# A change to a kernel

A Trainium2 kernel in raw Bass. Each change is traced through the code before it is run; then its result is given, and at the end why.

## The inputs

From the reference program:

~~~python
D_MODEL = 1024
BATCH = 1
SEQ = 256
DEPTH = 2
N_A = DEPTH // 2
N_B = DEPTH - N_A
N_DENSE = (DEPTH + 1) // 2
N_MOE = DEPTH // 2
GLA_HEADS = 4
GLA_DK = D_MODEL // 2 // GLA_HEADS
GLA_DV = D_MODEL // GLA_HEADS
GLA_QK = GLA_HEADS * GLA_DK
GLA_V = GLA_HEADS * GLA_DV
GLA_GATE_RANK = 16
GLA_GATE_NORM = 16.0
GLA_CHUNK = 64
GLA_IN = 2 * GLA_QK + GLA_V + GLA_GATE_RANK + GLA_V
SB_HEADS = 8
SB_HEAD_DIM = D_MODEL // SB_HEADS
SB_BLOCK = 128
FFN_DIM = 2816
N_EXPERTS = 8
TOP_K = 2
EXPERT_DIM = 3584
RMS_EPS = 1e-6
CTX_LEN = 256
GRID_W = 64
N_EVEN = (DEPTH + 1) // 2
N_ODD = DEPTH // 2
A_GROUPS = 4
A_GROUP_DIM = 128
A_WIDTH = A_GROUPS * A_GROUP_DIM
A_CHUNK = 128
B_HEADS = 4
B_HEAD_DIM = 128
B_WIDTH = B_HEADS * B_HEAD_DIM
B_CONV = 3
GDN_CHUNK = 64
AB_SPLITS = (A_WIDTH, 2 * A_WIDTH, 2 * A_WIDTH + 3 * B_WIDTH, 2 * A_WIDTH + 4 * B_WIDTH,
             2 * A_WIDTH + 4 * B_WIDTH + 2 * B_HEADS)
AB_IN = 2 * A_WIDTH + 4 * B_WIDTH + 4 * B_HEADS
C_HEADS = 8
def setup_inputs(seed=0):
    out = dict(first_inputs(seed))
    for name, value in second_inputs(seed + 1).items():
        if name != "x":
            out[name + "_2"] = value
    return out
def setup_inputs(seed=0):
    import zlib
    import numpy as np
    out = dict(_drawn_inputs(seed))
    spreads = {}
    factors = {'ada_b_2': 2.747,
     'norm1_g_2': 4.412,
     'norm2_g_2': 3.21,
     'a_ln_g_2': 8.0,
     'a_ln_b_2': 24.552,
     'b_norm_g_2': 8.0,
     'mla_q_norm_g_2': 8.0,
     'mla_kv_norm_g_2': 8.0,
     'final_g_2': 8.034}
    for name, (base, spread) in spreads.items():
        noise = np.random.default_rng([zlib.crc32(name.encode()), seed]).standard_normal(out[name].shape)
        drawn = base * np.exp(spread * noise) if base else spread * noise
        out[name] = __import__('jax').numpy.asarray(drawn.astype(out[name].dtype))
    for name, factor in factors.items():
        out[name] = (out[name] * factor).astype(out[name].dtype)
    return out
~~~

## The kernel

This version passes the check below. Parts that the changes do not touch are left out, as marked.

~~~python
from contextlib import ExitStack
import numpy as np
import concourse.bass as bass
from concourse import mybir
F32 = mybir.dt.float32
U32 = mybir.dt.uint32
ALU = mybir.AluOpType
ACT = mybir.ActivationFunctionType
AXX = mybir.AxisListType.X
P = 128
D = 1024
KT = D // P
# ... lines 13 to 18 left out
SBH = 8
# ... lines 20 to 26 left out
GH = 4
# ... lines 28 to 35 left out
class Done:
    def __init__(self, sem, chain):
        self.sem, self.n, self.chain = sem, 0, chain
    def by(self, ins):
        ins.then_inc(self.sem, 1)
        self.n += 1
        self.chain[-1][self] = self.n
        return self.n
def build(nc, stream, params, where, out):
# ... lines 45 to 47 left out
    with ExitStack() as ctx:
# ... lines 49 to 61 left out
        ps = ctx.enter_context(nc.psum_tensor("ps", [P, 8, 512], F32))
# ... lines 63 to 67 left out
        chain = [{}]
        tile_used = Done(sem("tile_used"), chain)
        pe_done = Done(sem("pe_done"), chain)
        act_done = Done(sem("act_done"), chain)
        dve_done = Done(sem("dve_done"), chain)
        pool_done = Done(sem("pool_done"), chain)
# ... lines 74 to 90 left out
        def c(name, a=0, b=None):
            off, n = where[name]
            return par[:, off + a:off + (n if b is None else b)]
        cur = [0]
        def reset(at=0):
# ... lines 96 to 107 left out
        block = ctx.enter_context(nc.Block())
        @block.sync
        def _(sp):
            first = where["first"]
            sp.dma_start(par[:, 0:first], params[:, 0:first]).then_inc(params_in, 16)
            for t in range(RING):
                sp.dma_start(ring[:, t, :], stream[t]).then_inc(landed[t], 16)
            sp.dma_start(par[:, first:width], params[:, first:width]).then_inc(rest_in, 16)
# ... lines 116 to 165 left out
        def norm_T_steps(x, outs, tok0, scratch, bank0=0, at=0, keep=False):
            for t in range(TT):
                @block.scalar
                def _(act):
                    after_all(act)
                    link(act, act_done, nc.scalar.activation(scratch[:, t, :], x[:, t, :], ACT.Square,
                                                             accum_out=small[:, at + t:at + t + 1]))
            yield
            @block.vector
            def _(dve):
                dve.wait_ge(act_done.sem, act_done.n)
                link(dve, dve_done, nc.vector.tensor_scalar(small[:, at + 2:at + 4], small[:, at:at + 2], 1.0 / D, EPS,
                                                            ALU.mult, ALU.add))
            @block.gpsimd
            def _(pool):
                pool.wait_ge(dve_done.sem, dve_done.n)
                inverse_root(pool, small[:, at + 4:at + 6], small[:, at + 2:at + 4])
            yield
            for t in range(TT):
                @block.vector
                def _(dve):
                    dve.wait_ge(pool_done.sem, pool_done.n)
                    o, i_ = (scratch[:, t, :], x[:, t, :]) if keep else (scratch[:, t, 0:P], ident)
# ... lines 189 to 204 left out
                for q in range(2):
                    b = bank0 + (2 * t + q) % 3
                    @(block.vector, block.scalar)[q]
                    def _(eng):
                        eng.wait_ge(pe_done.sem, pe_done.n - 1 + q)
                        for dst, gain, shift in outs:
                            for j in range(4):
                                k = 4 * q + j
                                o, i_ = dst[:, k, tok0 + t * P:tok0 + t * P + P], ps[:, b, j * P:j * P + P]
# ... lines 214 to 233 left out
            def _(pe):
                after_all(pe)
        SQUARES, SPREADS, ROOTS = 128, 136, 140
        def wait_marks(eng, marks):
            for d, n in marks:
                eng.wait_ge(d.sem, n)
# ... lines 240 to 250 left out
        def out_stage(src, ktiles, ntt, x, outs_of, diag, gate=None, hidden_ready=None, kept=None, last_rows=None,
# ... lines 252 to 256 left out
            if gate:
                layer, which, streams, rows, scr = gate
# ... lines 259 to 261 left out
            def products(n, t, first):
# ... lines 263 to 265 left out
                def _(pe):
                    wait_marks(pe, marks)
                    claim(pe, b)
                    for k in range(ktiles):
                        at = first + k // kper
                        if t == 0 and k % kper == 0:
                            pe.wait_ge(landed[at % RING], 16 * (at // RING + 1))
# ... lines 273 to 298 left out
            def add(n, t, summed, rows_known):
# ... lines 300 to 312 left out
                def _(act):
                    act.wait_ge(dve_done.sem, dve_done.n)
                    at = SQUARES + 2 * t + n
# ... lines 316 to 330 left out
                def _(pool):
                    pool.wait_ge(dve_done.sem, dve_done.n)
                    inverse_root(pool, small[:, r:r + 1], small[:, v:v + 1])
            def scale(t):
                r = small[:, ROOTS + t:ROOTS + t + 1]
                @block.vector
                def _(dve):
                    dve.wait_ge(pool_done.sem, pool_done.n)
                    o, i_ = (diag[:, t, :], ident) if kept is None else (kept[:, t, :], x(t))
                    dve_done.by(nc.vector.tensor_scalar(o, i_, r, float(D) ** 0.5, ALU.mult, ALU.mult))
# ... lines 341 to 358 left out
            def fill(t, marks):
                for b, q in zip(turned[t], range(2)):
                    @(block.vector, block.scalar)[q]
                    def _(eng):
                        eng.wait_ge(pe_done.sem, marks[q])
                        for dst, gain, shift in outs_of(t):
                            for j in range(4):
                                k = 4 * q + j
                                o, i_ = dst[:, k, t * P:t * P + P], ps[:, b, j * P:j * P + P]
# ... lines 368 to 383 left out
                    def _(dve):
                        dve.wait_ge(pool_done.sem, pool_done.n)
                        dve_done.by(nc.vector.scalar_tensor_tensor(x(t)[:, cols], x(t)[:, cols], r, last_rows[:, cols],
                                                                   ALU.mult, ALU.mult))
# ... lines 388 to 390 left out
            for n in range(2):
                first = tile_used.n
# ... lines 393 to 414 left out
        def _(act):
            for t in range(TT):
                act.dma_start(h[:, t, :], out["x"][t * P:t * P + P, :]).then_inc(x_in, 16)
        @block.gpsimd
        def _(pool):
            pool_done.by(nc.gpsimd.memset(half_pow, -0.5))
        for eng in (block.tensor, block.scalar, block.vector, block.gpsimd):
            @eng
            def _(e):
                e.wait_ge(params_in, 16)
                e.wait_ge(x_in, 16 * TT)
# ... lines 426 to 428 left out
        def _(dve):
            dve_done.by(nc.vector.memset(cond, 0.0))
        @block.scalar
        def _(act):
            act.wait_ge(dve_done.sem, dve_done.n)
            link(act, act_done, nc.scalar.activation(cond[:, :, 0:2], c("cond").rearrange("p (k n) -> p k n", k=KT),
                                                     ACT.Silu))
# ... lines 436 to 463 left out
                def _(dve):
                    after_all(dve)
                    dve_done.by(nc.vector.tensor_copy(arow[:, n % 2, :], ps[:, 7, 0:256]))
                yield
            @block.tensor
            def _(pe):
                after_all(pe)
                spread(pe, groups - 1)
            @block.vector
            def _(dve):
                after_all(dve)
                dve_done.by(nc.vector.tensor_tensor(ada_flat[:, 0:16 * groups], ps[:, 6, 0:16 * groups],
                                                    c("ada_b", 0, 16 * groups), ALU.add))
# ... lines 477 to 479 left out
            def _(dve):
                after_all(dve)
                link(dve, dve_done, nc.vector.tensor_scalar(small[:, a:b_], small[:, a:b_], 1.0 / n, EPS,
                                                            ALU.mult, ALU.add))
            @block.gpsimd
            def _(pool):
                after_all(pool)
                inverse_root(pool, small[:, a + 16:b_ + 16], small[:, a:b_])
# ... lines 488 to 533 left out
            def _(pool):
                pool_done.by(nc.gpsimd.memset(aT, 0.0))
# ... lines 536 to 545 left out
            def _(dve):
                after_all(dve)
                dve_done.by(nc.vector.tensor_copy(glr[0:16, :], ps[0:16, 0, 0:SEQ]))
# ... lines 549 to 567 left out
            def _(dve):
                after_all(dve)
                dve_done.by(nc.vector.scalar_tensor_tensor(la, ps[:, 1:3, :], 0.0, tmp, ALU.min, ALU.subtract))
# ... lines 571 to 598 left out
            def _(act):
                after_all(act)
                link(act, act_done, nc.scalar.activation(expe, expe, ACT.Exp))
                link(act, act_done, nc.scalar.activation(de, bend, ACT.Exp))
# ... lines 603 to 605 left out
            def _(pe):
                after_all(pe)
# ... lines 608 to 615 left out
            def _(pe):
                after_all(pe)
# ... lines 618 to 734 left out
        def _(pool):
            after_all(pool)
            pool_done.by(nc.gpsimd.tensor_copy(later_cond, cond))
# ... lines 738 to 755 left out
            def _(dve):
                dve.wait_ge(tile_used.sem, tile_used.n)
                rows_copied[n] = dve_done.by(nc.vector.tensor_copy(later_rows[:, n % 2, :], ps[:, 3, 0:256]))
# ... lines 759 to 774 left out
            def _(e):
                e.wait_ge(rest_in, 16 * (1 + TT))
# ... lines 777 to 799 left out
            def _(pe):
                begin(pe, 0)
                wait_marks(pe, ready[0])
                up(pe, 0, [slice(0, P)])
# ... lines 804 to 834 left out
        def _(dve):
            dve_done.by(nc.vector.memset(small[:, 480:496], 0.0))
# ... lines 837 to 868 left out
        def _(pool):
            pool.wait_ge(dve_done.sem, dve_done.n)
            inverse_root(pool, small[:, 166:168], small[:, 164:166])
# ... lines 872 to 894 left out
        kT, qT = take(SBH, SEQ), take(SBH, SEQ)
# ... lines 896 to 904 left out
        def _(act):
            nc.scalar.preload_act_table_set("natural_log_exp_and_others")
# ... lines 907 to 917 left out
            def _(pe):
                weights(pe)
                claim(pe, 0)
                part(pe, 0)
            finish()
            @block.tensor
            def _(pe):
                tile_used.by(part(pe, 1))
# ... lines 926 to 928 left out
            def _(dve):
                dve.wait_ge(tile_used.sem, tile_used.n)
                keys_known[n] = dve_done.by(nc.vector.tensor_copy(of_pair(kT, n), ps[:, 0, :]))
                freed[0] = [(dve_done, dve_done.n)]
# ... lines 933 to 1035 left out
        def _(pe):
            pe.wait_ge(dve_done.sem, dve_done.n)
# ... lines 1038 to 1098 left out
        def _(dve):
            dve_done.by(nc.vector.tensor_tensor(wsel[:, :, 0], top[:, :, 1], top[:, :, 0], ALU.subtract))
        @block.scalar
        def _(act):
            act.wait_ge(dve_done.sem, dve_done.n)
            act_done.by(nc.scalar.activation(wsel[:, :, 1], wsel[:, :, 0], ACT.Exp))
# ... lines 1105 to 1111 left out
        def _(dve):
            dve.wait_ge(pe_done.sem, ranks_summed)
            link(dve, dve_done, nc.vector.tensor_copy(rank_count.rearrange("p t n -> p (t n)"), ps[:, 4, 0:24]))
            dve_done.by(pick_of(dve, 0))
        first_picked = dve_done.n
        @block.vector
        def _(dve):
            link(dve, dve_done, nc.vector.tensor_reduce(over[:, 0:1], rank_count[:, TT, :], AXX, ALU.max))
            dve_done.by(nc.vector.tensor_scalar(flag, over[:, 0:1], float(CAP), None, ALU.is_gt))
# ... lines 1121 to 1222 left out
        def ctx_columns(t, q):
            (_, _), (gain, shift) = first_mod
            for j in range(4):
                k = 4 * q + j
                o, i_ = hT[:, k, t * P:t * P + P], ps[:, 6 + q, j * P:j * P + P]
# ... lines 1228 to 1238 left out
        def _(pe):
# ... lines 1240 to 1242 left out
            for e in range(EXPERTS):
                at = e * per
                pe.wait_ge(moe_tokens, e + 1)
                for s in range(nf if e == 0 else 0):
                    pe.wait_ge(landed[slot(at + s)], wait_of(at + s))
# ... lines 1248 to 1312 left out
        def _(act):
            wait_marks(act, routed)
            for e in range(EXPERTS):
                for s in range(nf):
# ... lines 1317 to 1319 left out
                    if e == 0 and s - 1 in ROWS_AT:
                        n = ROWS_AT.index(s - 1)
                        act.wait_ge(moe_rows, n + 2)
                        nc.scalar.activation(place[:, 4 * n + 2:4 * n + 4, :].rearrange("p e t -> p (e t)"), ps[:, 7, :],
                                             ACT.Copy).then_inc(moe_rows_out, 1)
# ... lines 1325 to 1484 left out
        def two_norms(t):
            gain_row = c("final1")
            taken = {}
            for first in (True, False):
                @block.scalar
                def _(act):
                    q = 1 if first else 0
                    act.wait_ge(pe_done.sem, last_spread[t]) if first else act.wait_ge(dve_done.sem, taken[0])
# ... lines 1493 to 1495 left out
                def _(dve):
                    q = 0 if first else 1
                    dve.wait_ge(pe_done.sem, last_spread[t]) if first else dve.wait_ge(act_done.sem, act_done.n - 1)
# ... lines 1499 to 1520 left out
            def _(pool):
                pool.wait_ge(dve_done.sem, dve_done.n)
                inverse_root(pool, r, v)
            @block.vector
            def _(dve):
                dve.wait_ge(pool_done.sem, pool_done.n)
                dve_done.by(nc.vector.tensor_scalar(lat_diag[:, t, :], ident, r[:, 0:1], float(D) ** 0.5,
                                                    ALU.mult, ALU.mult))
            return dve_done.n
        def lat_columns(t, scaled):
            (gain, shift), _ = first_mod
            marks = []
            for q in range(2):
# ... lines 1534 to 1543 left out
                def _(eng):
                    eng.wait_ge(pe_done.sem, pe_done.n)
                    for j in range(4):
                        k = 4 * q + j
                        o, i_ = hT[:, k, SEQ + t * P:SEQ + t * P + P], ps[:, b, j * P:j * P + P]
# ... lines 1549 to 1556 left out
        def first_units(pe, n, tok):
            w = ring[:, (tile_used.n + n) % RING, :].rearrange("p (k n) -> p k n", k=KT)
            for half in range(2):
                for k in range(KT):
                    last = nc.tensor.matmul(ps[:, 4 + 2 * n + half, tok], w[:, k, half * P:half * P + P], hT[:, k, tok],
# ... lines 1562 to 1594 left out
        qT, kT = take(GH, 512), take(GH, 512)
        kt, vt = take(T4, GH * P), take(T4, GH * P)
        gT = take(GH, 512)
        osum = take(T4, GH * P)
# ... lines 1599 to 1602 left out
        W = GH * P
# ... lines 1604 to 1611 left out
        vecs = lambda x: x.unsqueeze(2).to_broadcast([P, GH, P])
        heads = lambda x: x.rearrange("p (h n) -> p h n", h=GH)
        both = lambda m: m.unsqueeze(1).to_broadcast([P, GH, P])
# ... lines 1615 to 1618 left out
        def marks_here():
            return [(d, n) for d, n in chain[-1].items() if n]
        def others(marks):
            return [(d, n) for d, n in marks if d not in (tile_used, pe_done)]
        def adopt(*lists):
            for marks in lists:
                for d, n in marks:
                    chain[-1][d] = max(chain[-1].get(d, 0), n)
        def leave(*banks):
            for b in banks:
                freed[b] = others(marks_here())
                busy.discard(b)
        def some_bank():
            while not set(range(8)) - busy:
# ... lines 1633 to 1635 left out
            adopt(freed[b])
# ... lines 1637 to 1640 left out
        def tile_products(kind, banks):
            halves = []
            w = None
            for half in range(2):
                while banks[half] in busy:
# ... lines 1646 to 1662 left out
        def evacuated(halves, banks, dsts, func, after=()):
            for mark, b, dst in zip(halves, banks, dsts):
                @block.scalar
                def _(act):
                    wait_marks(act, [mark, *after])
                    act_done.by(nc.scalar.activation(dst, ps[:, b, :], func))
                    freed[b] = [(act_done, act_done.n)]
                busy.discard(b)
        def value_rows(banks):
            while busy & set(banks):
# ... lines 1673 to 1700 left out
            values.extend(marks_here())
        def projections():
# ... lines 1703 to 1709 left out
            units_known.extend(marks_here())
            while not {3, 5} <= set(conv_done):
# ... lines 1712 to 1715 left out
            gates_of.extend(marks_here())
        def conv_steps(n, bank, cb):
            while n not in used:
                yield
            adopt([(tile_used, used[n])])
            kind = n // 2
            tap = lambda j, i: c("conv_qkv")[:, j * 12 + 2 * n + i:j * 12 + 2 * n + i + 1]
            full = [(qT, kT, cb)[kind][:, (2 * n + i) % 4 if kind < 2 else i, :] for i in range(2)]
            @block.scalar
            def _(act):
                after_all(act)
                for i in range(2):
                    act_done.by(nc.scalar.activation(cb[:, i, :], ps[:, bank[i], :], ACT.Copy, scale=tap(1, i)))
# ... lines 1729 to 1741 left out
            def _(act):
                after_all(act)
                for i in range(2):
                    act_done.by(nc.scalar.activation(full[i], cb[:, i, :], ACT.Silu))
# ... lines 1746 to 1748 left out
                def _(act):
                    after_all(act)
                    for i in range(2):
                        act_done.by(nc.scalar.activation(cb[:, i, :], full[i], ACT.Square))
# ... lines 1753 to 1765 left out
                def _(dve):
                    after_all(dve)
                    dve_done.by(nc.vector.tensor_scalar(st, ps[:, bank[0], 0:2 * T4], EPS, None, ALU.add))
                @block.gpsimd
                def _(pool):
                    after_all(pool)
                    inverse_root(pool, st, st)
# ... lines 1773 to 1819 left out
            conv_done[n] = marks_here()
# ... lines 1821 to 1824 left out
        def decay_lane():
# ... lines 1826 to 1836 left out
            def _(dve):
                after_all(dve)
                link(dve, dve_done, nc.vector.tensor_copy(abv.rearrange("p t n -> p (t n)"), ps[:, 2, 0:64]))
                dve_done.by(nc.vector.tensor_tensor(lal, abv[:, :, 0:8], bc8(c("dt_bias")), ALU.add))
# ... lines 1841 to 1885 left out
            def _(dve):
                after_all(dve)
                dve_done.by(nc.vector.scalar_tensor_tensor(bgs, egs, -1.0, beta, ALU.mult, ALU.mult))
            yield
            decays.extend(marks_here())
            leave(2)
        def mixed_rows():
            while not values or 1 not in conv_done:
                yield
            adopt(values, conv_done[1])
# ... lines 1896 to 1915 left out
            def _(dve):
                after_all(dve)
                for t in range(T4):
                    last = nc.vector.scalar_tensor_tensor(vn[:, t, :], vn[:, t, :], small[:, 24 + t:25 + t],
                                                          c("ln_g"), ALU.mult, ALU.mult)
# ... lines 1921 to 1923 left out
            def _(dve):
                for t in range(T4):
                    last = nc.vector.tensor_tensor(vn[:, t, :], vn[:, t, :], c("ln_b"), ALU.add)
                dve_done.by(last)
            yield
            while not units_known:
                yield
            adopt(units_known)
            for g in range(4):
                b = yield from some_bank()
                @block.tensor
                def _(pe):
                    after_all(pe)
                    for t in range(T4):
                        last = nc.tensor.matmul(ps[:, b, t * P:t * P + P], vn[:, t, g * P:g * P + P],
                                                c("ws", g * P, g * P + P), start=True, stop=True)
# ... lines 1940 to 1942 left out
                def _(dve):
                    after_all(dve)
                    bsr = c("bs", g * P, g * P + P).unsqueeze(1).to_broadcast([P, T4, P])
# ... lines 1946 to 1951 left out
            spatial.extend(marks_here())
        side_by_side([decay_lane(), projections(), conv_lane((2, 3), (4, 5), gT[:, 0:2, :]),
                      conv_lane((4, 5), (6, 7), gT[:, 2:4, :]), conv_lane((0, 1), (0, 1), osum[:, 0:2, :]), mixed_rows()])
        HB = P // 2
        blocks2 = [slice(0, HB), slice(HB, P)]
        compact = lambda x: x.rearrange("p (h n) -> p h n", h=GH)
        small_both = lambda m: m.unsqueeze(1).to_broadcast([P, GH, HB])
        ident_c = c("ident_c")
        CW = GH * HB
        arrived = {}
        room += [vn[:, t, :] for t in range(T4)]
        order_of = ((0, 1, 2, 3), (1, 0, 3, 2))
        hs_of = lambda n: slice(n * P, n * P + P)
        hc_of = lambda n: slice(n * HB, n * HB + HB)
        class Strand:
            def __init__(self, d):
                self.d = d
                self.pairs = [room.pop(0) for _ in range(2)]
                self.attn = [room.pop(0) for _ in range(2)]
                self.start, self.xt, self.ul, self.full, self.S, self.rows, self.kdec = (room.pop(0) for _ in range(7))
                self.b_level, self.b_prep, self.b_pair, self.b_state = (4 * d + n for n in range(4))
                self.tri = c(f"tri{d}")
                self.src, self.dst = (blocks2[0], blocks2[1]) if d == 0 else (blocks2[1], blocks2[0])
                self.prepared, self.begun, self.inverted, self.crossed, self.solved = [], [], [], [], []
            def level(self, lev):
                return small_both(c(f"lev{self.d}_{lev}"))
# ... lines 1978 to 1983 stand in the diff
            for step, T in enumerate(order_of[x.d]):
                while step >= 2 and len(lane_marks[x.d]) < step - 1 or len(x.begun) < step:
                    yield
                if step >= 2:
                    adopt(lane_marks[x.d][step - 2])
                if step:
                    adopt(x.begun[step - 1])
                tok = slice(T * P, T * P + P)
                pair, at = x.pairs[step % 2], x.attn[step % 2]
                Atc, A6 = pair[:, 0:CW], pair[:, CW:W]
                UM, TM = x.start[:, 0:CW], x.start[:, CW:W]
                gc = gcs[:, T, cols]
                def products(left, right):
                    @block.tensor
                    def _(pe):
                        after_all(pe)
# ... lines 2000 to 2013 stand in the diff
                def _(dve):
                    after_all(dve)
                    for n in range(GH):
                        last = nc.vector.tensor_scalar(at[:, hs_of(n)], ps[:, b, hs_of(n)], gc[:, n:n + 1], 0.0,
                                                       ALU.subtract, ALU.min)
                    dve_done.by(last)
                yield
                products(lambda n: col(beta, T, n).to_broadcast([P, P]), lambda n: ident)
                @block.scalar
                def _(act):
# ... lines 2024 to 2051 stand in the diff
                    after_all(pe)
                    for n in range(GH):
                        for b_ in blocks2:
                            last = nc.tensor.matmul(ps[b_, b, hc_of(n)], UM[b_, hc_of(n)], ident_c[b_, :],
                                                    start=True, stop=True)
                    pe_done.by(last)
                @block.gpsimd
                def _(pool):
                    after_all(pool)
                    pool_done.by(nc.gpsimd.tensor_tensor(heads(at), heads(at), both(x.tri), ALU.mult))
                yield
                @block.scalar
                def _(act):
                    after_all(act)
                    act_done.by(nc.scalar.activation(TM, ps[:, b, 0:CW], ACT.Copy))
                x.prepared.append(marks_here())
                yield
        def invert(x):
            X, TM = x.xt[:, 0:CW], x.xt[:, CW:W]
            UM, XT = x.ul[:, 0:CW], x.ul[:, CW:W]
            @block.gpsimd
            def _(pool):
                after_all(pool)
                pool_done.by(nc.gpsimd.memset(x.full, 0.0))
            def masked(step, lev):
                @block.vector
                def _(dve):
                    after_all(dve)
                    dve_done.by(nc.vector.tensor_tensor(compact(X), compact(x.pairs[step % 2][:, 0:CW]), x.level(lev), ALU.mult))
            ahead = False
            for step in range(T4):
                while len(x.prepared) <= step:
                    yield
                adopt(x.prepared[step])
                if not ahead:
                    masked(step, 1)
                    yield
                for lev in range(1, 6):
                    UM0, TM0 = (x.start[:, 0:CW], x.start[:, CW:W]) if lev == 1 else (UM, TM)
                    @block.tensor
                    def _(pe):
                        after_all(pe)
                        for n in range(GH):
# ... lines 2095 to 2101 left out
                    def _(act):
                        after_all(act)
                        act_done.by(nc.scalar.activation(XT, ps[:, x.b_level, 0:CW], ACT.Copy))
                    copied = act_done.n
                    if lev < 5:
                        masked_at, ahead = (step, lev + 1), True
                    else:
                        masked_at, ahead = (step + 1, 1), len(x.prepared) > step + 1
                    if ahead:
                        if lev == 5:
                            adopt(x.prepared[step + 1])
                        @block.vector
                        def _(dve):
                            dve.wait_ge(pe_done.sem, first_known)
                            if lev == 5:
                                wait_marks(dve, x.prepared[step + 1])
                            dve_done.by(nc.vector.tensor_tensor(compact(X), compact(x.pairs[masked_at[0] % 2][:, 0:CW]),
# ... lines 2119 to 2121 left out
                    def _(pe):
                        pe.wait_ge(act_done.sem, copied)
                        after_all(pe)
                        for n in range(GH):
# ... lines 2126 to 2128 left out
                            for b_ in blocks2:
                                last = nc.tensor.matmul(ps[b_, x.b_pair, hc_of(GH + n)], UM0[b_, hc_of(n)],
# ... lines 2131 to 2133 left out
                    if lev == 1 and step:
                        while len(x.crossed) < step:
                            yield
                        adopt(x.crossed[step - 1])
                    if lev == 5 and step:
                        while len(x.solved) < step:
                            yield
                        adopt(x.solved[step - 1])
                    @block.vector
                    def _(dve):
# ... lines 2144 to 2147 left out
                        else:
                            for b_ in blocks2:
                                last = nc.vector.tensor_tensor(heads(x.full)[b_, :, b_], compact(UM)[b_],
                                                               compact(ps[:, x.b_pair, 0:CW])[b_], ALU.subtract)
                        dve_done.by(last)
                    if lev == 1:
                        x.begun.append(marks_here())
                    if lev == 5:
                        x.inverted.append(marks_here())
                    yield
        def follow(x):
            b, cols, S, r_ = x.b_state, x.cols(), x.S, x.rows
            for step, T in enumerate(order_of[x.d]):
                tok = slice(T * P, T * P + P)
                be, bgc, eg = beta[:, T, cols], bgs[:, T, cols], egs[:, T, cols]
                ed, ge = ed_all[:, T, cols], ge_all[:, T, cols]
                pair, at = x.pairs[step % 2], x.attn[step % 2]
                A6, side = pair[:, CW:W], pair[x.dst, CW:W]
                @block.gpsimd
                def _(pool):
                    after_all(pool)
                    nc.gpsimd.tensor_tensor(heads(r_), heads(vt[:, T, :]), vecs(be), ALU.mult)
                    pool_done.by(nc.gpsimd.tensor_tensor(heads(x.kdec), heads(kt[:, T, :]), vecs(ed), ALU.mult))
                if step:
                    @block.tensor
                    def _(pe):
                        after_all(pe)
                        for n in range(GH):
                            last = nc.tensor.matmul(ps[:, b, hs_of(n)], kT[:, n, tok], S[:, hs_of(n)], start=True, stop=True)
# ... lines 2177 to 2179 left out
                    def _(dve):
                        after_all(dve)
                        for n in range(GH):
                            hs = hs_of(n)
# ... lines 2184 to 2188 left out
                    def _(pe):
                        after_all(pe)
                        for n in range(GH):
                            last = nc.tensor.matmul(ps[:, b, hs_of(n)], qT[:, n, tok], S[:, hs_of(n)], start=True, stop=True)
                        pe_done.by(last)
                    yield
                    if step % 2 == 0:
                        @block.scalar
                        def _(act):
                            after_all(act)
                            for n in range(GH):
                                last = nc.scalar.activation(osum[:, T, hs_of(n)], ps[:, b, hs_of(n)], ACT.Copy,
                                                            scale=eg[:, n:n + 1])
                            act_done.by(last)
                    else:
                        while T not in arrived:
                            yield
                        adopt(arrived[T])
                        @block.vector
                        def _(dve):
                            after_all(dve)
                            for n in range(GH):
                                o = osum[:, T, hs_of(n)]
                                last = nc.vector.scalar_tensor_tensor(o, ps[:, b, hs_of(n)], eg[:, n:n + 1], o,
# ... lines 2213 to 2215 left out
                while len(x.inverted) <= step:
                    yield
                adopt(x.inverted[step])
                @block.tensor
                def _(pe):
                    after_all(pe)
                    for n in range(GH):
# ... lines 2223 to 2228 left out
                def _(act):
                    after_all(act)
                    act_done.by(nc.scalar.activation(side, ps[x.dst, b, 0:CW], ACT.Copy))
                yield
                @block.tensor
                def _(pe):
                    after_all(pe)
                    for n in range(GH):
                        last = nc.tensor.matmul(ps[x.src, b, hc_of(n)], side[:, hc_of(n)],
                                                heads(x.full)[x.dst, n, x.dst], start=True, stop=True)
# ... lines 2239 to 2241 left out
                def _(dve):
                    after_all(dve)
                    dve_done.by(nc.vector.tensor_scalar(heads(x.full)[x.src, :, x.dst], compact(ps[:, b, 0:CW])[x.src],
                                                        -1.0, None, ALU.mult))
                yield
                @block.tensor
                def _(pe):
                    after_all(pe)
                    for n in range(GH):
                        last = nc.tensor.matmul(ps[:, b, hs_of(n)], x.full[:, hs_of(n)], r_[:, hs_of(n)],
# ... lines 2252 to 2256 left out
                def _(act):
                    after_all(act)
                    act_done.by(nc.scalar.activation(r_, ps[:, b, :], ACT.Copy))
                yield
                if step < T4 - 1:
                    @block.tensor
                    def _(pe):
                        after_all(pe)
                        for n in range(GH):
                            last = nc.tensor.matmul(ps[:, b, hs_of(n)], x.kdec[:, hs_of(n)], r_[:, hs_of(n)],
# ... lines 2267 to 2270 left out
                    def _(dve):
                        after_all(dve)
                        if step == 0:
                            last = nc.vector.tensor_copy(S, ps[:, b, :])
                        else:
                            for n in range(GH):
                                hs = hs_of(n)
# ... lines 2278 to 2282 left out
                def _(pe):
                    after_all(pe)
                    for n in range(GH):
                        last = nc.tensor.matmul(ps[:, b, hs_of(n)], at[:, hs_of(n)], r_[:, hs_of(n)], start=True, stop=True)
                    pe_done.by(last)
                yield
                if step == 0:
                    @block.scalar
                    def _(act):
                        after_all(act)
                        act_done.by(nc.scalar.activation(osum[:, T, :], ps[:, b, :], ACT.Copy))
                else:
                    @block.vector
                    def _(dve):
                        after_all(dve)
                        dve_done.by(nc.vector.tensor_tensor(osum[:, T, :], osum[:, T, :], ps[:, b, :], ALU.add))
                if step % 2 == 0:
                    arrived[T] = marks_here()
                lane_marks[x.d].append(marks_here())
                yield
            lanes_end.extend(others(marks_here()))
# ... lines 2304 to 2311 left out
        def tail_turn(half):
            @block.tensor
            def _(pe):
                claim(pe, 4, 5)
                pe.wait_ge(dve_done.sem, tail_scaled[half])
                for n in range(GH):
# ... lines 2318 to 2324 left out
            def _(dve):
                cols = slice(2 * half * P, (2 * half + 2) * P)
                for n in range(GH):
# ... lines 2328 to 2333 left out
        def tail_norm(half):
            while min(len(lane_marks[d]) for d in range(2)) < 2 * half + 2:
                yield
            adopt(*(lane_marks[d][2 * half + 1] for d in range(2)))
# ... lines 2338 to 2340 left out
            def _(act):
                after_all(act)
                for t in range(2):
                    for n in range(GH):
                        m = GH * t + n
# ... lines 2346 to 2351 left out
            def _(dve):
                after_all(dve)
                dve_done.by(nc.vector.tensor_scalar(v, sq, 1.0 / P, EPS, ALU.mult, ALU.add))
            @block.gpsimd
            def _(pool):
                after_all(pool)
                inverse_root(pool, root, v)
            yield
            @block.vector
            def _(dve):
                after_all(dve)
                for t in range(2):
                    x = heads(osum[:, 2 * half + t, :])
                    last = nc.vector.tensor_tensor(x, x, vecs(root[:, GH * t:GH * t + GH]), ALU.mult)
# ... lines 2366 to 2385 left out
        conv_sides = Done(conv_side, chain)
        def conv_feed_forward(layer, ntok, finish, ready):
# ... lines 2388 to 2402 left out
            def up(pe, f, tok):
                w = ring[:, (t0 + f) % RING, :].rearrange("p (k n) -> p k n", k=KT)
                for half in range(2):
                    for k in range(KT):
                        last = nc.tensor.matmul(ps[:, 2 * BANKS_CONV[f % RING] + half, tok],
                                                w[:, k, half * P:half * P + P], hT[:, k, tok],
# ... lines 2409 to 2427 left out
            def _(act):
                for f in range(nf):
# ... lines 2430 to 2433 left out
                    for half, buf in enumerate((cg, cu)):
                        nc.scalar.activation(buf[:, b, :], ps[:, 2 * b + half, 0:ntok], ACT.Copy,
# ... lines 2436 to 2439 left out
            def _(dve):
                for f in range(nf):
                    b = BANKS_CONV[f % RING]
                    dve.wait_ge(conv_centre, 2 * (c0 + f + 1))
                    for half, buf in enumerate((cg, cu)):
                        x, o = ps[:, 2 * b + half, 0:ntok], buf[:, b, :]
# ... lines 2446 to 2448 left out
                    for half, buf in enumerate((cg, cu)):
                        x, o = ps[:, 2 * b + half, 0:ntok], buf[:, b, :]
# ... lines 2451 to 2499 left out
        def key_lane():
# ... lines 2501 to 2503 left out
            def part(pe, t, k0, first):
                at = first + k0 // 4
                if t == 0:
                    pe.wait_ge(landed[at % RING], 16 * (at // RING + 1))
# ... lines 2508 to 2515 left out
            first = tile_used.n
            @block.tensor
            def _(pe):
                for t in range(3):
                    part(pe, t, 0, first)
# ... lines 2521 to 2528 left out
            def _(dve):
                after_all(dve)
                for t in range(T4):
                    dve_done.by(nc.vector.tensor_copy(zkv[:, t, :], ps[:, t, 0:320]))
# ... lines 2533 to 2562 left out
            def _(dve):
                after_all(dve)
                nc.vector.tensor_scalar(ckvT[:, 0, :], ps[:, 0, :], c("kv_n")[:, 0:1], None, ALU.mult)
                dve_done.by(nc.vector.tensor_copy(krT, ps[:, 2, :]))
            @block.scalar
            def _(act):
                after_all(act)
                act_done.by(nc.scalar.activation(ckvT[:, 1, :], ps[:, 1, :], ACT.Copy, scale=c("kv_n")[:, 1:2]))
# ... lines 2571 to 2593 left out
                    def _(dve):
                        wait_marks(dve, [known])
                        free[b] = [(dve_done, dve_done.by(nc.vector.tensor_copy(dst, ps[:, b, :])))]
                else:
                    @block.scalar
                    def _(act):
                        wait_marks(act, [known])
                        free[b] = [(act_done, act_done.by(nc.scalar.activation(dst, ps[:, b, :], ACT.Copy)))]
# ... lines 2602 to 2608 left out
            def _(pe):
                after_all(pe)
# ... lines 2611 to 2614 left out
            def _(dve):
                after_all(dve)
                for t in range(TT):
                    dve_done.by(nc.vector.tensor_copy(zq[:, t, :], ps[:, 4 + t, 0:384]))
# ... lines 2619 to 2651 left out
            def _(pe):
                after_all(pe)
# ... lines 2654 to 2674 left out
                def _(act):
                    after_all(act)
                    act_done.by(nc.scalar.activation(qnT[:, 4 * n:4 * n + 4, :].rearrange("p h t -> p (h t)"),
                                                     ps[:, 6:8, :].rearrange("p b n -> p (b n)"), ACT.Copy))
# ... lines 2679 to 2689 left out
            def _(dve):
                after_all(dve)
                dve_done.by(nc.vector.tensor_copy(qrT.rearrange("p k t -> p (k t)"), ps[:, 4:6, :]))
# ... lines 2693 to 2714 left out
                    def _(dve):
                        after_all(dve)
                        link(dve, dve_done, nc.vector.reduce_max(st[:, 0:1], ps[:, b0, :], AXX))
                        dve_done.by(nc.vector.tensor_scalar(st[:, 1:2], st[:, 0:1], -scale, None, ALU.mult))
                    yield
                    @block.scalar
                    def _(act):
                        after_all(act)
                        act_done.by(nc.scalar.activation(pp, ps[:, b0, :], ACT.Exp, bias=st[:, 1:2], scale=scale,
                                                         accum_out=st[:, 2:3]))
# ... lines 2725 to 2757 left out
                def _(dve):
                    after_all(dve)
                    dve_done.by(nc.vector.tensor_copy(oT[:, hh, :], ps[:, b0, 0:SEQ]))
# ... lines 2761 to 2768 left out
        (sc_l, sh_l), _ = modulation(1, 1, c("norm2_1"))
# ... lines 2770 to 2790 left out
def weight_stream(i, order):
# ... lines 2792 to 2796 left out
    def rows(w, col, cols=512, kper=4):
# ... lines 2798 to 2875 left out
def parameters(i):
# ... lines 2877 to 2929 left out
        before = (j < k) if d == 0 else (j > k)
# ... lines 2931 to 2946 left out
    where, at = {"first": sum(out[name].shape[1] for name in early)}, 0
# ... lines 2948 to 2970 left out
~~~

## The check

Each version is built for the chip and then run in the instruction-level simulator with its race detector on. The run must end, and the outputs must be finite and agree with the reference within bounds. A version can fail by a data race, a semaphore race, a deadlock, NaN or inf, wrong values, a read of memory that it has not written, or a refusal by the build. The simulator fills memory that was never written with NaN and refuses most reads of bytes that still belong to an earlier tile. The race detector takes semaphore waits and drains, with what follows from them, as order. Queue order serves between TensorE's matmuls and transposes, except in the row-tile case below; on another engine it does not order a compute instruction's write after an earlier compute instruction's read, whatever the distance. It also counts as data races, when nothing orders them, two engines on one PSUM bank and 32-partition quadrant, reads included; two matmuls from different row tiles of one tiling mode into one bank and quadrant; and two Pool instructions in which different Q7 cores both read or both write the same 16 partitions, the cores being counted from each operand's start partition. A wait on an engine's compute instruction covers its earlier compute instructions. Most reads of SBUF or PSUM bytes last written under another tensor's name are refused, padding included.

## Change 1, to the kernel above

~~~diff
--- before.py
+++ after.py
@@ -1978,6 +1978,9 @@
             def cols(self):
                 return slice(4 * self.d, 4 * self.d + GH)
         strands = [Strand(d) for d in range(2)]
+        key_products = [c("ws"), c("bs")]
+        query_products = [c("ln_g"), c("ln_b")]
+        keys_kept, queries_kept, taken_again = {}, {}, {}
         def prepare(x):
             b, cols = x.b_prep, x.cols()
             col = lambda m, T, n: m[:, T, 4 * x.d + n:4 * x.d + n + 1]
@@ -2000,14 +2003,19 @@
                         for n in range(GH):
                             last = nc.tensor.matmul(ps[:, b, hs_of(n)], left(n), right(n), start=True, stop=True)
                         pe_done.by(last)
-                def times(first, compacted):
+                def times(first, by):
                     @block.vector
                     def _(dve):
                         after_all(dve)
                         for o, rows, cs in ((Atc, blocks2[0], blocks2[0]), (Atc, blocks2[1], blocks2[1]), (A6, x.src, x.dst)):
-                            i_ = heads(first)[rows, :, cs] if compacted is None else compact(o)[rows]
-                            last = nc.vector.tensor_tensor(compact(o)[rows], i_, heads(ps[:, b, :])[rows, :, cs], ALU.mult)
+                            i_ = heads(first)[rows, :, cs] if first is not None else compact(o)[rows]
+                            last = nc.vector.tensor_tensor(compact(o)[rows], i_, heads(by)[rows, :, cs], ALU.mult)
                         dve_done.by(last)
+                def keep(buf):
+                    @block.scalar
+                    def _(act):
+                        after_all(act)
+                        act_done.by(nc.scalar.activation(buf, ps[:, b, :], ACT.Copy))
                 products(lambda n: col(lal, T, n).to_broadcast([P, P]), lambda n: x.tri)
                 yield
                 @block.vector
@@ -2024,28 +2032,59 @@
                     after_all(act)
                     act_done.by(nc.scalar.activation(at, at, ACT.Exp))
                 yield
-                times(at, None)
-                yield
-                products(lambda n: kT[:, n, tok], lambda n: kT[:, n, tok])
-                yield
-                times(None, True)
+                times(at, ps[:, b, :])
+                yield
+                of_keys, of_queries = key_products[T % 2], query_products[T % 2]
+                again = step % 2
+                if again:
+                    while T not in keys_kept:
+                        yield
+                    adopt(keys_kept[T])
+                    times(None, of_keys)
+                else:
+                    if step:
+                        while T - 2 not in taken_again:
+                            yield
+                        adopt(taken_again[T - 2])
+                    products(lambda n: kT[:, n, tok], lambda n: kT[:, n, tok])
+                    yield
+                    times(None, ps[:, b, :])
+                    keep(of_keys)
+                    keys_kept[T] = marks_here()
                 yield
                 @block.gpsimd
                 def _(pool):
                     after_all(pool)
                     link(pool, pool_done, nc.gpsimd.tensor_tensor(compact(UM), compact(Atc), x.level(0), ALU.mult))
                     pool_done.by(nc.gpsimd.tensor_tensor(compact(UM), small_both(ident_c), compact(UM), ALU.subtract))
-                @block.tensor
-                def _(pe):
-                    pe.wait_ge(dve_done.sem, dve_done.n)
-                    for n in range(GH):
-                        last = nc.tensor.matmul(ps[:, b, hs_of(n)], kT[:, n, tok], qT[:, n, tok], start=True, stop=True)
-                    pe_done.by(last)
-                yield
-                @block.vector
-                def _(dve):
-                    dve.wait_ge(pe_done.sem, pe_done.n)
-                    dve_done.by(nc.vector.tensor_tensor(at, at, ps[:, b, :], ALU.mult))
+                if again:
+                    while T not in queries_kept:
+                        yield
+                    @block.vector
+                    def _(dve):
+                        wait_marks(dve, queries_kept[T])
+                        dve_done.by(nc.vector.tensor_tensor(at, at, of_queries, ALU.mult))
+                    taken_again[T] = marks_here()
+                else:
+                    copied_keys = [(act_done, chain[-1][act_done])]
+                    @block.tensor
+                    def _(pe):
+                        pe.wait_ge(dve_done.sem, dve_done.n)
+                        wait_marks(pe, copied_keys)
+                        for n in range(GH):
+                            last = nc.tensor.matmul(ps[:, b, hs_of(n)], kT[:, n, tok], qT[:, n, tok], start=True, stop=True)
+                        pe_done.by(last)
+                    multiplied = [(pe_done, pe_done.n)]
+                    yield
+                    @block.vector
+                    def _(dve):
+                        wait_marks(dve, multiplied)
+                        dve_done.by(nc.vector.tensor_tensor(at, at, ps[:, b, :], ALU.mult))
+                    @block.scalar
+                    def _(act):
+                        act.wait_ge(dve_done.sem, dve_done.n)
+                        act_done.by(nc.scalar.activation(of_queries, ps[:, b, :], ACT.Copy))
+                    queries_kept[T] = [(act_done, act_done.n)]
                 yield
                 @block.tensor
                 def _(pe):
~~~

### Trace

1. The hunks, in order.
- Hunk 1: `key_products = [c("ws"), c("bs")]` and `query_products = [c("ln_g"), c("ln_b")]` turn four parameter regions of `par` into scratch. Three Python dicts of marks are added.
- Hunk 2: `times` takes the second factor as `by`; `keep(buf)` is a ScalarE copy of bank `b` to `buf`. Here `b` is `x.b_prep`, bank 1 for strand 0 and bank 5 for strand 1.
- Hunk 3: on odd steps the key and query products are read from scratch; on even steps they are computed, used and copied. The waits around the query product are rewritten.

2. Shapes. `mixed_rows` reads `c("ws", g * P, g * P + P)` and the same of `bs` for g = 0..3, so each spans at least 512 columns. `ln_g` and `ln_b` are combined with `vn[:, t, :]`, which is sliced to g = 3, so 512 columns. With `A_GROUPS` 4 and `A_CHUNK` 128, the width 4 * 128 = 512 agrees. `keep` copies `ps[:, b, :]`, 512 fp32, one bank. ScalarE may read PSUM and write SBUF. `heads(by)` makes [P, 4, 128]. No tile is added, so no space grows.

3. Which products are shared? `order_of = ((0, 1, 2, 3), (1, 0, 3, 2))`, `again = step % 2`.
- Step 0: strand 0 has T=0 and fills slot 0; strand 1 has T=1 and fills slot 1.
- Step 1: strand 0 has T=1 and reads slot 1; strand 1 has T=0 and reads slot 0.
- Step 2: strand 0 has T=2 and refills slot 0; strand 1 has T=3 and refills slot 1.
- Step 3: strand 0 has T=3, strand 1 has T=2, each reading the other's slot.
The operands `kT[:, n, tok]` and `qT[:, n, tok]` contain no direction, and `keep` copies the whole bank before any mask. Both blocks and the `x.src`, `x.dst` corner are cut from the full matrix. The values equal those computed before.

4. Can the generators wait on each other for ever? Strand 0 step 1 waits for `keys_kept[1]` and `queries_kept[1]`, set by strand 1 step 0, which has no cross wait. The same holds mirrored. Step 2 waits for `taken_again[T - 2]`: T=2 needs key 0, set by strand 1 at step 1; T=3 needs key 1, set by strand 0 at step 1. Step 1 of the other strand needs its own `begun` of length 1, which comes from `invert` at step 0. The `lane_marks` and `arrived` waits point to the same or earlier steps. No cycle arises. On the chip every new wait names a count already issued, since the blocks run as they are written (`copied = act_done.n` depends on this), so the queues cannot form a cycle either.

5. Are the parameters still being read when first overwritten? `ws` is last read by the TensorE matmuls in `mixed_rows`, issued in the previous `side_by_side`. `keep` waits through `after_all(act)` for the lane's `dve_done` of `times`, which follows this lane's `pe_done`. Those TensorE and VectorE instructions come later on their queues than the reads of `ws` and `bs`, and a wait on an instruction covers its engine's earlier ones. For `ln_g` and `ln_b` the copy has `act.wait_ge(dve_done.sem, dve_done.n)`, the global count, so every earlier VectorE read is covered. Among the printed lines no later read of these names appears; the left-out ones cannot be examined. The load DMA precedes those same reads.

6. Even step, bank `b`. `products` writes it, VectorE reads it in `times(None, ps[:, b, :])`, then `keep` reads it after `after_all(act)`, which includes that `dve_done`. Two engines do not meet there. Does the query matmul overwrite the bank while ScalarE still copies? TensorE waits `dve_done.n` and `copied_keys`, where `chain[-1][act_done]` is the lane's newest ScalarE mark. The Pool block between adds only `pool_done`, so this mark is that of `keep`. The key exists because `Exp` on `at` was counted earlier. Closed by `wait_marks(pe, copied_keys)`.

7. Even step, queries. `multiplied` is captured before the yield, so other lanes cannot move it. VectorE waits for it and multiplies; ScalarE then waits `dve_done.n` and copies. The bank passes TensorE to VectorE to ScalarE. The next writer is the `UM` matmul after a yield, under `after_all(pe)`; the lane's chain now holds this `act_done`. The bank is free by then. The PSUM page of the Trainium skill makes reads by two engines of one bank and quadrant an error, so the ScalarE wait is essential, and it is present.

8. Odd step: `times(at, ps[:, b, :])` writes `Atc` and `A6`, and `times(None, of_keys)` now follows on VectorE without a TensorE hop. The VectorE page of the Trainium skill says a same-engine read after write is not made safe by the pipeline drain. Does `after_all(dve)` wait on VectorE's own counter? Its body is left out. In `conv_steps`, `act_done.by(nc.scalar.activation(full[i], cb[:, i, :], ACT.Silu))` is followed, three left-out lines later, by a ScalarE block with `after_all(act)` that reads `full[i]` into `Square`. Those lines have to hold that block's decorator, and the nesting takes another, so a foreign hop hardly fits. `after_all(dve)` walks the chain including VectorE's own counter; `Done.by` records its counter in `chain[-1]`. The lane's `dve_done` is thus waited.

9. Odd step, key scratch. `adopt(keys_kept[T])` brings in the other lane's `act_done` of `keep`, because `marks_here()` comes after it. The following `after_all(dve)` waits for it, so the bytes are written before they are read. The SBUF operands `compact(o)[rows]` and `heads(by)[rows, :, cs]` start on the same partition, 0 or 64, so no two inputs start in different quadrants.

10. Odd step, `at` in place. VectorE waits only `queries_kept[T]`, a ScalarE mark. Is its write of `at` ordered after the earlier read of `at` in `times(at, ...)`? The `after_all(dve)` inside `times(None, of_keys)` already waited for that instruction on this queue, so the later write follows. The `Exp` writer was waited for by the first `times`. The Pool block beside it reads `Atc` and writes `UM`, not `at`. The later Pool multiplication by `x.tri` uses `after_all(pool)` and sees this `dve_done`.

11. Refill at step 2. `taken_again[T]` is taken after the query multiplication, so its `dve_done` covers both scratch reads. `adopt(taken_again[T - 2])` precedes `keep`, whose `after_all` waits for it; the query copy waits the global VectorE count. The refill cannot pass the reads.

12. Removed pieces. On odd steps the two matmuls vanish along with the waits on `pe_done`. The `UM` matmul on the odd step needs the bank clear of the beta read, and `after_all(pe)` includes that `dve_done`. `Done.by` counts each increment as it is emitted and these waits take their values from its counts, so no wait depends on a removed count.

13. Forecast: a pass. The riskiest new access is the odd-step read and rewrite of `Atc` directly after its VectorE write, closed by `after_all(dve)` in `times`, with its own-engine wait inferred from the `Silu` to `Square` pair. Next is the bank handover to the query matmul, closed by `wait_marks(pe, copied_keys)`. The remaining doubt is an unseen later reader of the four parameters.

Verdict before the run: it passes the check (chance of passing: 90 in 100).

### Result

The version passed the check. It also gave the right result on a Trainium2 chip.

## Why change 1 passed

A near version failed with a data race:

~~~text
PsumBankConflict: PSUM bank conflict (core 0): Activation READ(ps) and the earlier DVE READ(ps) both use PSUM bank 1, partitions 0-31, and nothing orders them: the earlier instruction is DVE instruction #655 and engine Activation is only synchronized with DVE instructions through #651.
Prior Instruction I-12417 : DVE TensorTensor wait:S[pe_done]>=104 out=[dt.float32@arena_set+17728:[[19968, 128], [1, 512]]] in=[dt.float32@arena_set+17728:[[19968, 128], [1, 512]], dt.float32@ps_set+512:[[4096, 128], [1, 512]]] op=AluOpType.mult  update:S[dve_done]++1
[cut]
~~~

From that version to this one:

~~~diff
--- before.py
+++ after.py
@@ -2083,5 +2083,5 @@
                     @block.scalar
                     def _(act):
-                        wait_marks(act, multiplied)
+                        act.wait_ge(dve_done.sem, dve_done.n)
                         act_done.by(nc.scalar.activation(of_queries, ps[:, b, :], ACT.Copy))
                     queries_kept[T] = [(act_done, act_done.n)]
~~~

After an even step's query matmul, two engines read the same PSUM bank `b` (bank 1 for strand 0). VectorE multiplies `at` by `ps[:, b, :]`, and ScalarE copies `ps[:, b, :]` into `of_queries`. Neither writes the bank, but the check and the PSUM page of the Trainium skill both count two engines' unordered accesses to one bank and quadrant as a conflict, reads included. The copy's `act.wait_ge(dve_done.sem, dve_done.n)` is placed straight after the multiply's `dve_done.by`, so it waits for exactly that multiply.

In the near version the copy had `wait_marks(act, multiplied)`. That names only `pe_done`, the same mark the multiply waits for, so both reads become ready together. The message fits: Activation READ against DVE READ of bank 1, the DVE one being instruction #655, a `mult` waiting on `pe_done`, with Activation synchronized only through #651.

The other risks close as well. `copied_keys` holds the query matmul behind the key copy, `adopt(keys_kept[T])` and `queries_kept[T]` order the borrowed reads, and `taken_again` orders the refill.

The trace in hindsight. The forecast was right. Step 7 decided it: it called the ScalarE wait essential because two reads of one bank collide, and the near version failed there. Step 8 inferred from the `Silu` to `Square` pair that `after_all(dve)` waits on its own engine, since the body is left out; the run found no race on that path. Step 13's doubt about an unseen later reader of `ws`, `bs`, `ln_g` or `ln_b` is settled for the outputs checked, as they agreed with the reference and were right on a chip.

To carry over. When a change adds a second engine's read of a PSUM bank that another engine already reads, check that one read waits on the other's completion; a shared wait on the producing matmul does not order them.
